# A change to a kernel

A Trainium2 kernel in raw Bass. Each change is traced through the code before it is run; then its result is given, and at the end why.

## The inputs

From the reference program:

~~~python
D_MODEL = 2048
BATCH = 1
SEQ = 256
DEPTH = 1
BRANCH_W = D_MODEL // 2
N_BRANCHES = 3
CONV_A_WIDTH = 31
ATT_PATTERNS = ((128, 1), (512, 4), (2048, 16))
ATT_GROUPS = len(ATT_PATTERNS)
ATT_HEADS = 8
ATT_HEAD_DIM = BRANCH_W // ATT_HEADS
ATT_W = ATT_GROUPS * ATT_HEADS * ATT_HEAD_DIM
ATT_BLOCK = 128
CONV_C_WIDTH = 3
OFF_Q = 2 * BRANCH_W
OFF_K = OFF_Q + ATT_W
OFF_V = OFF_K + ATT_W
OFF_C = OFF_V + ATT_W
OFF_G = OFF_C + 3 * BRANCH_W
N_IN = OFF_G + N_BRANCHES * D_MODEL
MOE_EXPERTS = 64
MOE_TOPK = 8
MOE_GROUPS = 8
MOE_TOPK_GROUPS = 4
MOE_FFN = D_MODEL // 8
MOE_SHARED_FFN = MOE_FFN
MOE_ROUTED_SCALE = 2.5
MOE_BLOCK = 128
LN_EPS = 1e-5
NEG_INF = -1e30
kernel_name = "hybrid_gated_conformer_dilated_shortconv_moe"
_drawn_inputs = setup_inputs
def setup_inputs(seed: int = 0) -> dict:
    key = jax.random.key(seed)
    ks = jax.random.split(key, 21)
    L, D, F = DEPTH, D_MODEL, MOE_FFN
    beta = (8.0 * DEPTH) ** -0.25
    def nrm(k, shape, scale):
        return jax.random.normal(k, shape, jnp.float32) * scale
    return {
        "x": nrm(ks[0], (BATCH, SEQ, D), 1.0),
        "w_in": nrm(ks[1], (L, D, N_IN), D ** -0.5),
        "conv_a_w": nrm(ks[2], (L, CONV_A_WIDTH, BRANCH_W), CONV_A_WIDTH ** -0.5),
        "conv_a_b": nrm(ks[3], (L, BRANCH_W), 0.01),
        "ln_a_g": 1.0 + nrm(ks[4], (L, BRANCH_W), 0.01),
        "ln_a_b": nrm(ks[5], (L, BRANCH_W), 0.01),
        "conv_c_w": nrm(ks[6], (L, CONV_C_WIDTH, BRANCH_W), CONV_C_WIDTH ** -0.5),
        "w_branch": nrm(ks[7], (L, N_BRANCHES, BRANCH_W, D), BRANCH_W ** -0.5),
        "w_out": nrm(ks[8], (L, D, D), D ** -0.5 * beta),
        "ln1_g": 1.0 + nrm(ks[9], (L, D), 0.01),
        "ln1_b": nrm(ks[10], (L, D), 0.01),
        "router_w": nrm(ks[11], (L, D, MOE_EXPERTS), D ** -0.5),
        "router_bias": nrm(ks[12], (L, MOE_EXPERTS), 0.01),
        "w_gate": nrm(ks[13], (L, MOE_EXPERTS, D, F), D ** -0.5),
        "w_up": nrm(ks[14], (L, MOE_EXPERTS, D, F), D ** -0.5),
        "w_down": nrm(ks[15], (L, MOE_EXPERTS, F, D), F ** -0.5 * beta),
        "ws_gate": nrm(ks[16], (L, D, MOE_SHARED_FFN), D ** -0.5),
        "ws_up": nrm(ks[17], (L, D, MOE_SHARED_FFN), D ** -0.5),
        "ws_down": nrm(ks[18], (L, MOE_SHARED_FFN, D), MOE_SHARED_FFN ** -0.5 * beta),
        "ln2_g": 1.0 + nrm(ks[19], (L, D), 0.01),
        "ln2_b": nrm(ks[20], (L, D), 0.01),
    }
def setup_inputs(seed=0):
    import zlib
    import numpy as np
    out = dict(_drawn_inputs(seed))
    spreads = {}
    factors = {'conv_a_b': 3.419, 'ln_a_g': 4.488, 'ln_a_b': 10.77, 'ln2_g': 33.893, 'ln2_b': 33.377}
    for name, (base, spread) in spreads.items():
        noise = np.random.default_rng([zlib.crc32(name.encode()), seed]).standard_normal(out[name].shape)
        drawn = base * np.exp(spread * noise) if base else spread * noise
        out[name] = __import__('jax').numpy.asarray(drawn.astype(out[name].dtype))
    for name, factor in factors.items():
        out[name] = (out[name] * factor).astype(out[name].dtype)
    return out
~~~

## The kernel

This version passes the check below. Parts that the changes do not touch are left out, as marked.

~~~python
from contextlib import ExitStack
import concourse.bass as bass
from concourse import mybir
P = 128
F32 = mybir.dt.float32
F32R = mybir.dt.float32r
I32 = mybir.dt.int32
U32 = mybir.dt.uint32
ACT = mybir.ActivationFunctionType
ALU = mybir.AluOpType
AX_X = mybir.AxisListType.X
KB = 1024
# ... lines 13 to 25 left out
RING = 6
# ... lines 27 to 29 left out
        self.ring = j % 4
        self.bank = j % 2
        self.half = j % 2
# ... lines 33 to 37 left out
def build(nc, x, w_in, conv_a_w, conv_a_b, ln_a_g, ln_a_b, conv_c_w, w_branch, w_out, ln1_g, ln1_b,
          router_w, router_bias, w_gate, w_up, w_down, ws_gate, ws_up, ws_down, ln2_g, ln2_b, out):
    DEPTH, D, N_IN = w_in.shape
    assert DEPTH == 1
    TOK = x.shape[1]
    TT = TOK // P
# ... lines 44 to 46 left out
    TAPS_A = conv_a_w.shape[1]
# ... lines 48 to 53 left out
    E = w_gate.shape[1]
    F = w_gate.shape[3]
    FT = F // P
    QUADS = E // 4
    ALPHA = float((2.0 * DEPTH) ** 0.25)
# ... lines 59 to 66 left out
    with ctx:
        base0 = -(-nc.sbuf_base // 32) * 32
        def at(name, shape, dt, kb):
            return nc.alloc_sbuf_tensor_at(name, shape, dt, offset=base0 + int(kb * KB))
        def sem(name):
            return ctx.enter_context(nc.semaphore(name))
# ... lines 73 to 123 left out
        acc = at("acc", [P, TT, D], F32, 144)
        ln_g = at("ln_g", [P, D], F32, 128)
        ln_b = at("ln_b", [P, D], F32, 136)
        ring = [at(f"ring{r}", [P, 2, 2048], F32, 16 * r) for r in range(RING)]
        h_hi = at("h_hi", [P, TT, D], F32R, 96)
        h_lo = at("h_lo", [P, TT, D], F32R, 112)
# ... lines 130 to 137 stand in the diff
        ln2_gt = at("ln2_gt", [P, D], F32, 136)
        ln2_bt = at("ln2_bt", [P, D], F32, 184)
        centred = at("centred", [P, TT, D], F32, 160)
# ... lines 141 to 148 left out
        extra = at("extra", [P, E], F32, 195.75)
# ... lines 150 to 172 left out
        before = at("before", [P, P], F32, 205.75)
        ps_proj = [nc.alloc_psum_tensor(f"ps_proj{r}", [P, 512], F32) for r in range(2)]
# ... lines 175 to 177 left out
        x_ring = turn_ring + [ps_t[:, 0:512], ps_t[:, 512:1024]]
        turned_p = [ps_s[0][:, 512:1024], ps_t[:, 0:768]]
        attended = [ps_t[:, 768:768 + P], ps_t[:, 768 + P:768 + 2 * P]]
# ... lines 181 to 187 stand in the diff
        quad_banks = [swing[1], ps_proj[0][:, :]] * 4
        rows_banks = [swing[1], ps_proj[1][:, :]] * 4
        job_banks = swing * 4
# ... lines 191 to 200 left out
        sh_down_v = ws_down.rearrange("e (t p) c -> e p t c", p=P)
        s_x = [sem(f"s_x{tt}") for tt in range(TT)]
        s_par, s_const, s_residue, s_turned, s_xhi, s_xlo = map(sem, (
            "s_par", "s_const", "s_residue", "s_turned", "s_xhi", "s_xlo"))
        s_raw = [sem(f"s_raw{r}") for r in range(2)]
        s_raw_first, s_hi_first, s_lo_first = map(sem, ("s_raw_first", "s_hi_first", "s_lo_first"))
        s_hi, s_lo, s_mm = map(sem, ("s_hi", "s_lo", "s_mm"))
        s_ev = [sem(f"s_ev{r}") for r in range(2)]
        s_scored, s_masked, s_exp, s_norm, s_pturn, s_pt, s_av, s_att = map(sem, (
            "s_scored", "s_masked", "s_exp", "s_norm", "s_pturn", "s_pt", "s_av", "s_att"))
        s_asig, s_glu, s_conv, s_asum, s_acent, s_asq, s_avar, s_astd, s_anorm, s_aout = map(sem, (
            "s_asig", "s_glu", "s_conv", "s_asum", "s_acent", "s_asq", "s_avar", "s_astd", "s_anorm", "s_aout"))
        s_main, s_wmain, s_summed, s_gsig, s_chsum, s_cbsum, s_wsum, s_osum = map(sem, (
            "s_main", "s_wmain", "s_summed", "s_gsig", "s_chsum", "s_cbsum", "s_wsum", "s_osum"))
        s_ctap, s_gated, s_added, s_brhi, s_brlo, s_mhi, s_mlo = map(sem, (
            "s_ctap", "s_gated", "s_added", "s_brhi", "s_brlo", "s_mhi", "s_mlo"))
        s_xr, s_lnp, s_var, s_std, s_scaled = map(sem, (
            "s_xr", "s_lnp", "s_var", "s_std", "s_scaled"))
        s_hturn, s_tokact, s_tokdve, s_hhi, s_hlo, s_rw, s_logit, s_score, s_chosen, s_count, s_counted, s_tab, s_bias = map(
            sem, ("s_hturn", "s_tokact", "s_tokdve", "s_hhi", "s_hlo", "s_rw", "s_logit", "s_score", "s_chosen", "s_count",
                  "s_counted", "s_tab", "s_bias"))
        s_tokturn, s_shgu, s_shsig, s_shhid, s_shturn, s_shht, s_shd, s_shacc = map(sem, (
# ... lines 223 to 228 stand in the diff
            "s_spread", "s_spreadt", "s_yhi", "s_ylo", "s_comb", "s_acc"))
        s_ln2p, s_done, s_turned_par, s_par_t, s_jobs, s_jobsel = map(sem, (
            "s_ln2p", "s_done", "s_turned_par", "s_par_t", "s_jobs", "s_jobsel"))
        s_stats, s_eps, s_rowchunk, s_yhic, s_yloc, s_mean, s_square, s_root, s_again, s_jobdone = map(sem, (
            "s_stats", "s_eps", "s_rowchunk", "s_yhic", "s_yloc", "s_mean", "s_square", "s_root", "s_again", "s_jobdone"))
        s_out = [sem(f"s_out{tt}") for tt in range(TT)]
        s_shifted = [sem(f"s_shifted{tt}") for tt in range(TT)]
        s_pool, s_dve = map(sem, ("s_pool", "s_dve"))
# ... lines 237 to 299 left out
        def stream(eng, per_unit, evacuate, after):
            prev = None
            for s in segs:
                def body(i, s=s, prev=prev):
                    for j in range(s["len"]):
                        u = Unit(s["base"], s["len"], i, j)
                        per_unit(s["name"], i, j, u)
                        if j >= 3:
                            if s["name"] == "out" and isinstance(i, int) and i == LAST_OUT:
                                for jj in (2, 3):
                                    evacuate(s["name"], i - 1, jj, Unit(s["base"], s["len"], i - 1, jj))
                            evacuate(s["name"], i, j - 3, Unit(s["base"], s["len"], i, j - 3))
                        elif s["name"] == "out" and isinstance(i, int) and i == LAST_OUT and j >= 1:
                            pass
                        elif not (isinstance(i, int) and i == 0):
                            jj = s["len"] + j - 3
                            evacuate(s["name"], i - 1, jj, Unit(s["base"], s["len"], i - 1, jj))
                        elif prev is not None:
                            jj = prev["len"] + j - 3
                            evacuate(prev["name"], prev["n"] - 1, jj, Unit(prev["base"], prev["len"], prev["n"] - 1, jj))
                        after(s["name"], i, j)
                body(0)
                if s["unroll"]:
                    for i in range(1, s["n"]):
                        body(i)
                elif s["name"] == "out":
                    with eng.Fori(1, s["n"] - 1) as i:
                        body(i)
                    body(s["n"] - 1)
                else:
                    with eng.Fori(1, s["n"]) as i:
                        body(i)
# ... lines 332 to 348 stand in the diff
            return isinstance(q, int) and q == QUADS - 1
        def job_count(eng):
            eng.wait_ge(s_jobs, 1)
            return eng.value_load(jobs[0:1, 0:1], min_val=0, max_val=MAX_JOBS)
        def evacuated(eng, name):
            for r in range(2):
                eng.wait_ge(s_ev[r], at_seg[name]["base"] // 2)
        def for_more_jobs(eng, n_jobs, job, then=None):
            with eng.If(n_jobs > 2):
                with eng.Fori(1, MAX_JOBS // 2) as i:
# ... lines 359 to 373 left out
        def _(sp):
            for tt in range(TT):
                sp.dma_start(x_rows[:, tt, :], x2[tt * P:(tt + 1) * P, :]).then_inc(s_x[tt], 16)
            def load_parameters():
                row = 0
                for v, k in ((conv_a_w[0, 0:16], 16), (conv_a_w[0, 16:TAPS_A], TAPS_A - 16), (conv_a_b, 1), (ln_a_g, 1),
                             (ln_a_b, 1), (conv_c_w[0], TAPS_C)):
                    sp.dma_start(par_rows[row:row + k, :], v).then_inc(s_par, 16)
                    row += k
            for s in segs:
                def body(i, s=s):
                    for c in range(s["len"] // 2):
                        u = Unit(s["base"], s["len"], i, 2 * c)
                        if is_first_unit(u):
                            whole = raw[u.raw][:, :].rearrange("p (t c) -> p t c", t=KT)
                            for h, landed in enumerate((s_raw_first, s_raw[u.raw])):
                                part = slice(h * (KT // 2), (h + 1) * (KT // 2))
                                sp.dma_start(whole[:, part, :], chunk(s["name"], i, c)[:, part, :]).then_inc(landed, 16)
                            continue
                        if not u.first:
                            sp.wait_ge(s_lo, u.n - 2)
                        if s["name"] == "gb" and c >= 4:
                            dst = raw[u.raw][:, :].rearrange("p (t c) -> p t c", t=CT)
                        else:
                            dst = raw[u.raw][:, :].rearrange("p (t c) -> p t c", t=KT)
                        sp.dma_start(dst, chunk(s["name"], i, c)).then_inc(s_raw[u.raw], 16)
                body(0)
                if s["name"] == "qk0":
                    load_parameters()
                with sp.Fori(1, s["n"]) as i:
                    body(i)
            for n, v in enumerate((sh_gate_v, sh_up_v)):
                sp.wait_ge(s_lo, units - 2 + 2 * n)
# ... lines 407 to 433 stand in the diff
            n_jobs = job_count(sp)
            load_job(0)
            for_more_jobs(sp, n_jobs, load_job)
            for tt in range(TT):
                for half in range(2):
                    cols = slice(half * (D // 2), (half + 1) * (D // 2))
                    sp.wait_ge(s_out[tt], half + 1)
                    sp.dma_start(out2[tt * P:(tt + 1) * P, cols], acc[:, tt, cols]).then_inc(s_done, 16)
            sp.wait_ge(s_done, 16 * 4)
        @block.gpsimd
        def _(pool):
# ... lines 445 to 460 left out
            for j in range(CT):
                pool.wait_ge(s_asig, j + 1)
                row = a_pad[:, j, TAPS_A - 1:]
                pool.tensor_tensor(row, row, a_sig[j % 2][:, :], ALU.mult).then_inc(s_glu, 1)
# ... lines 465 to 482 left out
            pool.dma_start(acc[:, :, :], x2.rearrange("(a p) c -> p a c", p=P)).then_inc(s_xr, 16)
# ... lines 484 to 494 left out
            pool.wait_ge(s_comb, 8 * QUADS)
# ... lines 496 to 498 left out
        def _(act):
            for n in range(8):
                act.wait_ge(s_turned, n + 1)
                tt, t = n // 4, n % 4 * 4
                nc.scalar.activation(x_hi[:, t:t + 4, tt * P:(tt + 1) * P],
                                     x_ring[n % 4].rearrange("p (t c) -> p t c", t=4), ACT.Copy).then_inc(s_xhi, 1)
# ... lines 505 to 563 left out
            def take_probs(half, head):
                for r in range(2):
# ... lines 566 to 569 left out
                    nc.scalar.activation(p_t[r][:, :, :],
                                         turned_p[r][:, 0:3 * (r + 1) * P].rearrange("p (a b) -> p a b", b=P),
                                         ACT.Copy).then_inc(s_pt, 1)
            def take_values(half, head):
                act.wait_ge(s_av, HALF * half + head + 1)
                for r in range(2):
                    nc.scalar.activation(branch[:, 1, HALF * half + head, r * P:(r + 1) * P], attended[r],
                                         ACT.Copy).then_inc(s_att, 1)
# ... lines 578 to 584 left out
            def after(name, i, j):
# ... lines 586 to 596 left out
                if not first and j >= 2 and name == "cb":
                    act.wait_ge(s_anorm, 1)
                    for c in range(4 * (j - 2), 4 * (j - 1)):
                        nc.scalar.activation(branch[:, 0, c, :], branch[:, 0, c, :], ACT.Silu,
                                             scale=par[:, c, TAPS_A + 1:TAPS_A + 2],
                                             bias=par[:, c, TAPS_A + 2:TAPS_A + 3]).then_inc(s_aout, 1)
                if name == "gb" and j == 6:
# ... lines 604 to 606 left out
                    nc.scalar.activation(branch_hi[:, :, :],
                                         branch[:, bass.ds(i // 2, 1), :, :].rearrange("p n t c -> p (n t) c"),
                                         ACT.Copy).then_inc(s_brhi, 1)
                if name == "out" and first and j < 3:
                    act.wait_ge(s_added, 20 + 2 * j)
                    for c in ((0, 1), (2,), (3,))[j]:
                        nc.scalar.activation(merged_hi[:, 4 * c:4 * c + 4, :], merged[:, 4 * c:4 * c + 4, :],
                                             ACT.Copy).then_inc(s_mhi, 1)
# ... lines 615 to 619 left out
            def turn_rows(tt):
                act.wait_ge(s_shifted[tt], 1)
                nc.scalar.activation(h_turn[:, tt, :].rearrange("p (t q) -> p t q", t=KT),
                                     acc[:, tt, :].rearrange("p (q t) -> p t q", t=KT), ACT.Copy).then_inc(s_hturn, 1)
            def take_tokens(n):
                act.wait_ge(s_tokturn, n + 1)
                tt, t = n // 4, n % 4 * 4
                nc.scalar.activation(xt[:, t:t + 4, tt * P:(tt + 1) * P],
                                     tok_bank[n].rearrange("p (t c) -> p t c", t=4), ACT.Copy).then_inc(s_tokact, 1)
            def round_rows(tt):
                act.wait_ge(s_hturn, tt + 1)
                nc.scalar.activation(h_hi[:, tt, :], h_turn[:, tt, :], ACT.Copy).then_inc(s_hhi, 1)
# ... lines 632 to 642 left out
            nc.scalar.activation(scores[:, :, :], swing[0][:, 0:TT * E].rearrange("p (a e) -> p a e", a=TT),
                                 ACT.Sigmoid).then_inc(s_score, 1)
            round_rows(1)
            def take_gathered(q, first, banks):
                for t in range(first, first + 4):
# ... lines 648 to 655 stand in the diff
            def take_hidden(p):
                act.wait_ge(s_hturned, p + 1)
                nc.scalar.activation(ht[:, :, :], swing[0][:, 0:F].rearrange("p (f c) -> p f c", f=FT),
                                     ACT.Copy).then_inc(s_ht, 1)
            def take_spread(n):
# ... lines 661 to 668 stand in the diff
            for tt in range(TT):
                act.wait_ge(s_unit if tt else s_shgu, tt + 1)
# ... lines 671 to 704 stand in the diff
                    act.wait_ge(s_gathered, job_tokens(i) + t + 1)
# ... lines 706 to 714 stand in the diff
            for_more_jobs(act, n_jobs, one_job)
            act.wait_ge(s_eps, 1)
            for tt in range(TT):
                act.wait_ge(s_mean, 1)
                nc.scalar.activation(square[:, :], acc[:, tt, :], ACT.Square, bias=minus_mean[:, tt:tt + 1],
                                     accum_out=squares[:, tt:tt + 1]).then_inc(s_square, 1)
                act.wait_ge(s_square, tt + 1)
                nc.scalar.activation(std[:, tt:tt + 1], squares[:, tt:tt + 1], ACT.Sqrt, scale=1.0 / D,
                                     bias=eps).then_inc(s_root, 1)
        @block.vector
        def _(dve):
# ... lines 726 to 731 left out
            for g in (1, 2):
                nc.vector.tensor_scalar(mask[:, g, :, :].rearrange("p a b -> p (a b)"), dist_mod[:, g - 1, :], 1.0,
                                        MASKED, ALU.min, ALU.mult).then_inc(s_residue, 1)
# ... lines 735 to 758 left out
            def evacuate(name, i, j, u):
# ... lines 760 to 819 left out
                elif name == "out":
                    if isinstance(i, int) and i == 0 and j == 0:
                        dve.wait_ge(s_xr, 16)
                    cols = acc[:, j % 2, bass.ds(512 * i + 2 * P * (j // 2), 2 * P)]
# ... lines 824 to 1052 left out
            def weights_of_slots(q, bank):
                dve.wait_ge(s_wmm, q + 1)
                for k in range(2):
                    for a in range(2):
                        rows = slice(a * SLOTS, (a + 1) * SLOTS)
                        parts = bank[rows, 8 * k:8 * k + 8].rearrange("p (h e) -> p e h", h=2)
                        nc.vector.tensor_reduce(slot_w[rows, k:k + 1], parts[:, 2 * k + a, :], AX_X, ALU.add
                                                ).then_inc(s_slotw, 1)
            def product(p, k):
# ... lines 1062 to 1064 left out
                nc.vector.scalar_tensor_tensor(out=hidden[:, :], in0=ps_proj[k][:, F:2 * F], scalar=slot_w[:, k:k + 1],
                                               in1=gate_sig[:, :], op0=ALU.mult, op1=ALU.mult).then_inc(s_hidden, 1)
            def take_rows(p, k):
                for half in range(2):
                    dve.wait_ge(s_yhi, 2 * p + half + 1)
                    cols = slice(half * 1024, (half + 1) * 1024)
                    nc.vector.tensor_tensor(y_lo[k][:, cols], y_half[half][:, :], y_hi[k][:, cols].bitcast(F32),
                                            ALU.subtract).then_inc(s_ylo, 1)
            def add_up(n, tt, banks):
                for c in range(4):
                    u = n + 4 * tt + c
                    dve.wait_ge(s_comb, u + 1)
                    cols = acc[:, tt, c * 512:(c + 1) * 512]
                    nc.vector.tensor_tensor(cols, banks[4 * tt + c], cols, ALU.add).then_inc(s_acc, 1)
            def select_job(i):
                dve.wait_ge(s_spread, QUADS + i)
                for a in range(2):
                    e = dve.value_load(job_expert[0:1, bass.ds(2 * i + a, 1)], min_val=0, max_val=E - 1)
                    first = dve.value_load(job_first[0:1, bass.ds(2 * i + a, 1)], min_val=0, max_val=TOK)
                    for tt in range(TT):
                        nc.vector.tensor_scalar(select[:, tt, a * SLOTS:(a + 1) * SLOTS],
                                                iota_slot[:, bass.ds(first, SLOTS)],
                                                slot_of[:, tt, bass.ds(e, 1)], None, ALU.is_equal).then_inc(s_jobsel, 1)
                    nc.vector.tensor_copy(quad_w[:, :, 0, a:a + 1], weight[:, :, bass.ds(e, 1)]).then_inc(s_jobsel, 1)
                    dve.wait_ge(s_jobsel, 8 * i + 4 * a + 3)
                    nc.vector.tensor_tensor(quad_w[:, :, 1, a:a + 1], weight[:, :, bass.ds(e, 1)],
                                            quad_w[:, :, 0, a:a + 1].bitcast(F32), ALU.subtract).then_inc(s_jobsel, 1)
            weights_of_tokens()
            select_quad(0, False)
            leave_rows(1)
            for tt in range(TT):
                dve.wait_ge(s_shsig, tt + 1)
# ... lines 1097 to 1121 stand in the diff
                    add_up(8 * (q - 1), 1, rows_banks)
                if is_last(q):
                    select_job(0)
                else:
                    select_quad(q + 1, True)
                take_rows(2 * q, 0)
# ... lines 1128 to 1134 stand in the diff
            dve.wait_ge(s_acc, 8 * (QUADS - 1))
            for tt in range(TT):
                add_up(8 * (QUADS - 1), tt, rows_banks)
            nc.vector.memset(eps, LN_EPS).then_inc(s_eps, 1)
            for c in range(4):
                dve.wait_ge(s_yhic, c + 1)
                cols = slice(c * 512, (c + 1) * 512)
                nc.vector.tensor_tensor(y_lo[0][:, cols], y_bank[c], y_hi[0][:, cols].bitcast(F32),
                                        ALU.subtract).then_inc(s_yloc, 1)
            dve.wait_ge(s_acc, 8 * QUADS)
            for tt in range(TT):
                for c in range(4):
                    n = 4 * tt + c
                    cols = acc[:, tt, c * 512:(c + 1) * 512]
                    dve.wait_ge(s_comb, 8 * QUADS + n + 1)
                    nc.vector.tensor_tensor_reduce(cols, last_bank[n % 4], cols, 1.0, 0.0, ALU.add, ALU.add,
                                                   chunk_sum[:, tt, c:c + 1]).then_inc(s_acc, 1)
            def one_job(i):
                select_job(i)
                dve.wait_ge(s_wmm, QUADS + i + 1)
                for a in range(2):
                    rows = slice(a * SLOTS, (a + 1) * SLOTS)
                    parts = swing[0][rows, 0:8].rearrange("p (h e) -> p e h", h=2)
                    nc.vector.tensor_reduce(slot_w[rows, 0:1], parts[:, a, :], AX_X, ALU.add).then_inc(s_slotw, 1)
                dve.wait_ge(s_slotw, 4 * (QUADS + 1) + 2 * i)
                product(PAIRS + i, 0)
                for half in range(2):
                    dve.wait_ge(s_yhi, 2 * (PAIRS + i - 1) + half + 1)
                    cols = slice(half * 1024, (half + 1) * 1024)
                    nc.vector.tensor_tensor(y_lo[0][:, cols], y_half[half][:, :], y_hi[0][:, cols].bitcast(F32),
                                            ALU.subtract).then_inc(s_ylo, 1)
                dve.wait_ge(s_acc, 8 * (QUADS + i))
                for tt in range(TT):
                    add_up(8 * (QUADS + i), tt, job_banks)
                dve.wait_ge(s_acc, 8 * (QUADS + i + 1))
# ... lines 1170 to 1175 left out
            dve.wait_ge(s_acc, 8 * (QUADS + 1))
            step(nc.vector.tensor_reduce(row_total, chunk_sum, AX_X, ALU.add))
            nc.vector.tensor_scalar(minus_mean, row_total, -1.0 / D, None, ALU.mult).then_inc(s_mean, 1)
# ... lines 1179 to 1182 left out
            for tt in range(TT):
# ... lines 1184 to 1186 left out
                for half in range(2):
                    cols = slice(half * (D // 2), (half + 1) * (D // 2))
                    nc.vector.scalar_tensor_tensor(out=acc[:, tt, cols], in0=centred[:, tt, cols], scalar=rstd[:, tt:tt + 1],
                                                   in1=ln2_bt[:, cols], op0=ALU.mult, op1=ALU.add).then_inc(s_out[tt], 1)
        @block.tensor
        def _(pe):
# ... lines 1193 to 1219 left out
            def multiply(name, i, j, u):
# ... lines 1221 to 1235 left out
                if w:
                    if j == 8:
                        pe.wait_ge(s_brlo, i + 1)
                    for half in range(2):
                        sums = wide_out(u)[:, half, :, :]
                        cols = slice(half * P, (half + 1) * P)
# ... lines 1242 to 1354 left out
            def turn_tokens(tt):
                pe.wait_ge(s_shifted[tt], 1)
                rows = acc[:, tt, :].rearrange("p (q t) -> p t q", t=KT)
                for n in range(4 * tt, 4 * tt + 4):
# ... lines 1359 to 1361 left out
                    ins.then_inc(s_tokturn, 1)
# ... lines 1363 to 1382 left out
            pe.wait_ge(s_w[0], 16)
# ... lines 1384 to 1388 left out
            shared_in(0, 1).then_inc(s_unit, 1)
            pe.wait_ge(s_chosen, 1)
            pe.wait_ge(s_tab, 2)
            count = lambda k: swing[1][:, k * E:(k + 1) * E]
# ... lines 1393 to 1396 left out
            pe.matmul(count(2), ones[:, :], chosen[:, 1, :], start=False, stop=True).then_inc(s_count, 1)
            pe.wait_ge(s_w[1], 16)
            shared_in(1, 0).then_inc(s_shgu, 1)
            shared_in(1, 1).then_inc(s_unit, 1)
            def gather_part(q, first, n, banks):
                for t in range(first, first + n):
                    if t >= 2:
                        pe.wait_ge(s_xt, 8 * q + t - 1)
# ... lines 1405 to 1417 left out
            pe.wait_ge(s_hlo, 2)
            gather_part(0, 0, 4, first_banks)
            pe.wait_ge(s_shhid, 2)
            pe.wait_ge(s_xt, 3)
            for f in range(FT):
                for tt in range(TT):
                    ins = pe.transpose(swing[0][:, f * TOK + tt * P:f * TOK + (tt + 1) * P],
                                       sh_hidden[tt][:, f * P:(f + 1) * P], ident[:, :])
# ... lines 1426 to 1456 stand in the diff
                    ins = pe.transpose(swing[0][:, f * P:(f + 1) * P], hidden[:, f * P:(f + 1) * P], ident[:, :])
                ins.then_inc(s_hturned, 1)
            def turn_select(k, tt, bank):
                return pe.transpose(bank[:, k * TOK + tt * P:k * TOK + (tt + 1) * P],
                                    select[:, tt, k * P:(k + 1) * P].bitcast(F32), ident[:, :])
            def turn_selects(bank):
                for k in range(2):
# ... lines 1464 to 1477 stand in the diff
                for c in range(4):
                    for a in range(2):
                        ins = pe.matmul(y_bank[c][a * SLOTS:(a + 1) * SLOTS, :], ht[:, f, a * SLOTS:(a + 1) * SLOTS],
                                        w[:, a, c * 512:(c + 1) * 512], start=(f == 0), stop=(f == FT - 1))
                    if by_chunk and j == 5 and c < 3:
                        ins.then_inc(s_rowchunk, 1)
                ins.then_inc(s_unit, 1)
            def combine(n, tt, pairs, banks):
                for c in range(4):
                    u = n + 4 * tt + c
                    if 4 * tt + c >= 2:
                        pe.wait_ge(s_acc, u - 1)
                    i = 0
                    for k in range(pairs):
                        for y in (y_hi[k], y_lo[k]):
                            ins = pe.matmul(banks[4 * tt + c], spread_t[:, k, tt * P:(tt + 1) * P], y[:, c * 512:(c + 1) * 512],
# ... lines 1494 to 1514 stand in the diff
                    combine(8 * (q - 1), 1, 2, rows_banks)
# ... lines 1516 to 1530 stand in the diff
                    pe.wait_ge(s_select, 4 * (q + 2))
                if is_first(q):
                    pe.wait_ge(s_spreadt, 1)
                gather_part(q + 1, 0, 4, quad_banks)
                pe.wait_ge(s_spreadt, q + 1)
                turn_hidden(p)
                gather_part(q + 1, 4, 4, quad_banks)
# ... lines 1538 to 1550 stand in the diff
            combine(8 * (QUADS - 1), 0, 2, rows_banks)
            turn_hidden(PAIRS)
            combine(8 * (QUADS - 1), 1, 2, rows_banks)
            pe.wait_ge(s_ht, PAIRS + 1)
            for tt in range(TT):
# ... lines 1556 to 1562 stand in the diff
                for c in range(4):
                    n = 4 * tt + c
                    pe.wait_ge(s_yloc, c + 1)
                    if n >= 4:
                        pe.wait_ge(s_acc, 8 * QUADS + n - 3)
# ... lines 1568 to 1571 left out
            def one_job(i):
                p = PAIRS + i
                pe.wait_ge(s_acc, 8 * (QUADS + i))
                pe.wait_ge(s_jobsel, 8 * (i + 1))
                for t in range(4):
                    if t >= 2:
                        pe.wait_ge(s_xt, job_tokens(i) + t - 1)
                    for b in range(4):
                        c = (4 * t + b) * P
                        for n, (h, tt) in enumerate(((h_hi, 0), (h_hi, 1), (h_lo, 0), (h_lo, 1))):
                            ins = pe.matmul(swing[t % 2][:, b * P:(b + 1) * P], h[:, tt, c:c + P],
                                            select[:, tt, 0:P], start=(n == 0), stop=(n == 3))
                    ins.then_inc(s_gathered, 1)
                pe.wait_ge(s_xt, job_tokens(i) + 4)
                for tt in range(TT):
                    ins = pe.matmul(swing[0][:, 0:8], select[:, tt, 0:P], quad_w[:, tt, :, :],
                                    start=(tt == 0), stop=(tt == TT - 1))
                ins.then_inc(s_wmm, 1)
                for tt in range(TT):
                    ins = turn_select(0, tt, swing[1])
# ... lines 1592 to 1602 stand in the diff
                for tt in range(TT):
                    combine(8 * (QUADS + i), tt, 1, job_banks)
            for_more_jobs(pe, n_jobs, one_job)
_INS = ['x', 'w_in', 'conv_a_w', 'conv_a_b', 'ln_a_g', 'ln_a_b', 'conv_c_w', 'w_branch', 'w_out', 'ln1_g', 'ln1_b',
# ... lines 1607 to 1626 left out
~~~

## The check

Each version is built for the chip and then run in the instruction-level simulator with its race detector on. The run must end, and the outputs must be finite and agree with the reference within bounds. A version can fail by a data race, a semaphore race, a deadlock, NaN or inf, wrong values, a read of memory that it has not written, or a refusal by the build. The simulator fills memory that was never written with NaN and refuses most reads of bytes that still belong to an earlier tile.

## Change 1, to the kernel above

~~~diff
--- before.py
+++ after.py
@@ -130,8 +130,9 @@
         h_turn = at("h_turn", [P, TT, D], F32, 176)
         y_hi = [at(f"y_hi{r}", [P, D], F32R, 128 + 8 * r) for r in range(2)]
         y_lo = [at(f"y_lo{r}", [P, D], F32R, 176 + 8 * r) for r in range(2)]
-        sh_ht = at("sh_ht", [P, FT, TOK], F32, 140)
-        sh_hidden = [at(f"sh_hidden{r}", [P, F], F32, 142 + r) for r in range(2)]
+        sh_ht = [at(f"sh_ht{f}", [P, TOK], F32, kb) for f, kb in ((0, 192), (1, 197.5))]
+        sh_hidden = [at(f"sh_hidden{r}", [P, F], F32, 203.5 + r) for r in range(2)]
+        first_gates = [at("first_gate0", [P, 2, 2048], F32, 128), at("first_gate1", [P, 2, 2048], F32, 176)]
         rw = at("rw", [P, KT, E], F32, 198.5)
         job_table = at("job_table", [P, MAX_JOBS, E], F32, 136)
         xt = at("xt", [P, KT, TOK], F32, 160)
@@ -181,7 +182,7 @@
         y_bank = [ps_s[c // 2][:, c % 2 * 512:(c % 2 + 1) * 512] for c in range(4)]
         y_half = [ps_s[0], ps_s[1]]
         swing = [ps_t[:, 0:512], ps_t[:, 512:1024]]
-        shared_bank = [ps_proj[0][:, :], ps_proj[1][:, :], swing[0], swing[1]]
+        shared_bank = [ps_proj[0][:, :], ps_proj[1][:, :], swing[1], swing[0]] + y_bank
         tok_bank = swing[:1] + y_bank[2:] + swing[1:] + y_bank
         last_bank = swing + [ps_proj[0][:, :], ps_proj[1][:, :]]
         first_banks = [swing[(t if t < 4 else t + 1) % 2] for t in range(8)]
@@ -223,6 +224,7 @@
             "s_tokturn", "s_shgu", "s_shsig", "s_shhid", "s_shturn", "s_shht", "s_shd", "s_shacc"))
         s_w = [sem(f"s_w{r}") for r in range(RING)]
         s_jobw = [sem(f"s_jobw{r}") for r in range(RING)]
+        s_first_gate = [sem(f"s_first_gate{j}") for j in range(2)]
         s_unit, s_select, s_gathered, s_xt, s_wmm, s_slotw, s_sig, s_hidden, s_hturned, s_ht = map(sem, (
             "s_unit", "s_select", "s_gathered", "s_xt", "s_wmm", "s_slotw", "s_sig", "s_hidden", "s_hturned", "s_ht"))
         s_spread, s_spreadt, s_yhi, s_ylo, s_comb, s_acc = map(sem, (
@@ -332,17 +334,24 @@
                 prev = s
         LAST_OUT = KT // 4 - 1
         last_order = (0, 2, 1, 3)
-        N_SHARED = 3
         PAIRS = E // 2
-        def unit_slot(j):
-            return (N_SHARED + j) % RING
-        def unit_loads(p, j):
-            return p + (N_SHARED + j) // RING + 1
-        def quads(eng, body):
-            body(0)
-            with eng.Fori(1, QUADS - 1) as q:
-                body(q)
-            body(QUADS - 1)
+        QUAD_SHARED = 5
+        def unit_number(p, j, extra):
+            return 6 * p + j + extra
+        def unit_slot(j, extra):
+            return (j + extra) % RING
+        def unit_loads(p, j, extra):
+            return p + (j + extra) // RING + 1
+        def is_first_gate(p, j):
+            return isinstance(p, int) and p == 0 and j < 2
+        def quads(eng, body, shared_down):
+            body(0, 0)
+            with eng.Fori(1, QUAD_SHARED) as q:
+                body(q, 0)
+            shared_down()
+            with eng.Fori(QUAD_SHARED, QUADS - 1) as q:
+                body(q, 1)
+            body(QUADS - 1, 1)
         def is_first(q):
             return isinstance(q, int) and q == 0
         def is_last(q):
@@ -407,27 +416,39 @@
                 sp.dma_start(ring[n][:, :, :].rearrange("p a m -> p (a m)"),
                              v[0:1, :, :].rearrange("e p m -> (e p) m")).then_inc(s_w[n], 16)
             sp.wait_ge(s_mm, units)
-            sp.dma_start(ring[2][:, :, :], sh_down_v[0]).then_inc(s_w[2], 16)
             def pair_source(j, e):
                 if j < 4:
                     return (gate_v, up_v)[j // 2][e, :, bass.ds(j % 2 * 2048, 2048)]
                 return down_v[e, :, bass.ds(j - 4, 1), :].rearrange("e p t c -> e p (t c)")
-            def load_quad(q):
+            def load_quad(q, extra):
                 for k in range(2):
                     p = 2 * q + k
                     for j in range(6):
-                        n = N_SHARED + 6 * p + j
+                        if is_first_gate(p, j):
+                            continue
+                        n = unit_number(p, j, extra)
                         if not (isinstance(n, int) and n < RING):
                             sp.wait_ge(s_unit, n - RING + 1)
-                        r = unit_slot(j)
+                        r = unit_slot(j, extra)
                         sp.dma_start(ring[r][:, :, :], pair_source(j, bass.ds(2 * p, 2)).rearrange("e p m -> p e m")
                                      ).then_inc(s_w[r], 16)
-            quads(sp, load_quad)
+                        if isinstance(n, int) and n in (RING - 1, RING):
+                            f = n - RING + 1
+                            if f == 0:
+                                sp.wait_ge(s_shifted[1], 1)
+                            else:
+                                sp.wait_ge(s_hlo, 2)
+                            sp.dma_start(first_gates[f][:, :, :], pair_source(f, bass.ds(0, 2)).rearrange("e p m -> p e m")
+                                         ).then_inc(s_first_gate[f], 16)
+            def load_shared_down():
+                sp.wait_ge(s_unit, 12 * QUAD_SHARED - RING + 1)
+                sp.dma_start(ring[0][:, :, :], sh_down_v[0]).then_inc(s_w[0], 16)
+            quads(sp, load_quad, load_shared_down)
             def load_job(i):
                 e = [sp.value_load(job_expert[0:1, bass.ds(2 * i + a, 1)], min_val=0, max_val=E - 1) for a in range(2)]
                 for j in range(6):
-                    sp.wait_ge(s_unit, N_SHARED + 6 * (PAIRS + i) + j - RING + 1)
-                    r = unit_slot(j)
+                    sp.wait_ge(s_unit, unit_number(PAIRS + i, j, 1) - RING + 1)
+                    r = unit_slot(j, 1)
                     for a in range(2):
                         sp.dma_start(ring[r][:, a, :], pair_source(j, bass.ds(e[a], 1)).rearrange("e p m -> (e p) m")
                                      ).then_inc(s_jobw[r], 16)
@@ -648,8 +669,8 @@
                     act.wait_ge(s_gathered, 8 * q + t + 1)
                     nc.scalar.activation(xt[:, 2 * t:2 * t + 2, :].rearrange("p a c -> p (a c)"), banks[t],
                                          ACT.Copy).then_inc(s_xt, 1)
-            def silu(p, k):
-                act.wait_ge(s_unit, N_SHARED + 6 * p + 4)
+            def silu(p, k, extra):
+                act.wait_ge(s_unit, unit_number(p, 4, extra))
                 if not (isinstance(p, int) and p == 0):
                     act.wait_ge(s_hidden, p)
                 nc.scalar.activation(gate_sig[:, :], ps_proj[k][:, 0:F], ACT.Silu).then_inc(s_sig, 1)
@@ -661,8 +682,8 @@
                 act.wait_ge(s_spread, n + 1)
                 nc.scalar.activation(spread_t[:, :, :], swing[int(is_first(n))].rearrange("p (k c) -> p k c", k=2),
                                      ACT.Copy).then_inc(s_spreadt, 1)
-            def take_rows(p, k):
-                act.wait_ge(s_unit, N_SHARED + 6 * (p + 1))
+            def take_rows(p, k, extra):
+                act.wait_ge(s_unit, unit_number(p + 1, 0, extra))
                 for half in range(2):
                     nc.scalar.activation(y_hi[k][:, half * 1024:(half + 1) * 1024], y_half[half][:, :],
                                          ACT.Copy).then_inc(s_yhi, 1)
@@ -671,34 +692,38 @@
                 nc.scalar.activation(sh_hidden[tt][:, :], ps_proj[tt][:, 0:F], ACT.Silu).then_inc(s_shsig, 1)
             take_gathered(0, 0, first_banks)
             act.wait_ge(s_shturn, 1)
-            nc.scalar.activation(sh_ht[:, :, :], swing[0].rearrange("p (f c) -> p f c", f=FT), ACT.Copy).then_inc(s_shht, 1)
+            for f in range(FT):
+                nc.scalar.activation(sh_ht[f][:, :], swing[0][:, f * TOK:(f + 1) * TOK], ACT.Copy).then_inc(s_shht, 1)
             take_gathered(0, 4, first_banks)
-            def quad(q):
-                silu(2 * q, 0)
+            for tt in range(TT):
+                act.wait_ge(s_tokturn, 4 * (tt + 1))
+                nc.scalar.activation(acc[:, tt, :], acc[:, tt, :], ACT.Copy, scale=ALPHA).then_inc(s_scaled, 1)
+            def quad(q, extra):
+                silu(2 * q, 0, extra)
                 if is_first(q):
                     take_spread(q)
                 take_hidden(2 * q)
                 if not is_first(q):
                     take_spread(q)
-                take_rows(2 * q, 0)
-                silu(2 * q + 1, 1)
+                take_rows(2 * q, 0, extra)
+                silu(2 * q + 1, 1, extra)
                 take_gathered(q + 1, 0, quad_banks)
                 take_hidden(2 * q + 1)
                 take_gathered(q + 1, 4, quad_banks)
-                take_rows(2 * q + 1, 1)
-            quads(act, quad)
+                take_rows(2 * q + 1, 1, extra)
+            quads(act, quad, lambda: None)
             n_jobs = job_count(act)
             def job_spread(i, bank):
                 act.wait_ge(s_spread, QUADS + i + 1)
                 nc.scalar.activation(spread_t[:, 0, :], bank[:, 0:TOK], ACT.Copy).then_inc(s_spreadt, 1)
-            silu(PAIRS, 0)
+            silu(PAIRS, 0, 1)
             take_hidden(PAIRS)
             job_spread(0, swing[0])
             for c in range(4):
                 if c < 3:
                     act.wait_ge(s_rowchunk, c + 1)
                 else:
-                    act.wait_ge(s_unit, N_SHARED + 6 * (PAIRS + 1))
+                    act.wait_ge(s_unit, unit_number(PAIRS + 1, 0, 1))
                 nc.scalar.activation(y_hi[0][:, c * 512:(c + 1) * 512], y_bank[c], ACT.Copy).then_inc(s_yhic, 1)
             def one_job(i):
                 for t in range(4):
@@ -706,9 +731,9 @@
                     nc.scalar.activation(xt[:, 4 * t:4 * t + 4, 0:2 * SLOTS], swing[t % 2].rearrange("p (a c) -> p a c", a=4),
                                          ACT.Copy).then_inc(s_xt, 1)
                 job_spread(i, swing[1])
-                silu(PAIRS + i, 0)
+                silu(PAIRS + i, 0, 1)
                 take_hidden(PAIRS + i)
-                act.wait_ge(s_unit, N_SHARED + 6 * (PAIRS + i + 1))
+                act.wait_ge(s_unit, unit_number(PAIRS + i + 1, 0, 1))
                 for half in range(2):
                     nc.scalar.activation(y_hi[0][:, half * 1024:(half + 1) * 1024], y_half[half][:, :],
                                          ACT.Copy).then_inc(s_yhi, 1)
@@ -1097,25 +1122,21 @@
                 nc.vector.tensor_tensor(sh_hidden[tt][:, :], ps_proj[tt][:, F:2 * F], sh_hidden[tt][:, :],
                                         ALU.mult).then_inc(s_shhid, 1)
             weights_of_slots(0, swing[1])
-            dve.wait_ge(s_hturn, 2)
-            dve.wait_ge(s_shd, 1)
-            for c in range(4):
-                cols = acc[:, 1, c * 512:(c + 1) * 512]
-                nc.vector.scalar_tensor_tensor(out=cols, in0=cols, scalar=ALPHA, in1=shared_bank[c],
-                                               op0=ALU.mult, op1=ALU.add).then_inc(s_shacc, 1)
-            dve.wait_ge(s_unit, N_SHARED)
-            for half in range(2):
-                cols = acc[:, 0, half * 1024:(half + 1) * 1024]
-                nc.vector.scalar_tensor_tensor(out=cols, in0=cols, scalar=ALPHA, in1=y_half[half][:, :],
-                                               op0=ALU.mult, op1=ALU.add).then_inc(s_shacc, 1)
-            dve.wait_ge(s_shacc, 6)
-            def quad(q):
+            def add_shared():
+                dve.wait_ge(s_acc, 8 * (QUAD_SHARED - 1))
+                for n in range(8):
+                    dve.wait_ge(s_shd, n + 1)
+                    cols = acc[:, n // 4, n % 4 * 512:(n % 4 + 1) * 512]
+                    nc.vector.tensor_tensor(cols, shared_bank[n], cols, ALU.add).then_inc(s_shacc, 1)
+                dve.wait_ge(s_shacc, 8)
+            def quad(q, extra):
                 dve.wait_ge(s_slotw, 4 * (q + 1))
                 product(2 * q, 0)
                 if is_first(q):
                     count_jobs()
                     job_tables()
                 else:
+                    dve.wait_ge(s_scaled, 2)
                     if not (isinstance(q, int) and q == 1):
                         dve.wait_ge(s_acc, 8 * (q - 1))
                     add_up(8 * (q - 1), 0, rows_banks)
@@ -1128,7 +1149,7 @@
                 product(2 * q + 1, 1)
                 weights_of_slots(q + 1, swing[0])
                 take_rows(2 * q + 1, 1)
-            quads(dve, quad)
+            quads(dve, quad, add_shared)
             n_jobs = job_count(dve)
             dve.wait_ge(s_slotw, 4 * (QUADS + 1))
             product(PAIRS, 0)
@@ -1426,31 +1447,37 @@
             ins.then_inc(s_shturn, 1)
             pe.wait_ge(s_xt, 4)
             gather_part(0, 4, 1, first_banks)
-            pe.wait_ge(s_shht, 1)
+            pe.wait_ge(s_shht, 2)
             gather_part(0, 5, 3, first_banks)
             pe.wait_ge(s_xt, 7)
             slot_weights(swing[1])
-            pe.wait_ge(s_w[2], 16)
-            for tt in (1, 0):
-                for c in range(4):
-                    if tt and c == 2:
-                        pe.wait_ge(s_xt, 8)
-                    elif tt and c == 3:
-                        pe.wait_ge(s_slotw, 4)
+            def shared_down():
+                pe.wait_ge(s_w[0], 16 * unit_loads(2 * QUAD_SHARED, 0, 0))
+                pe.wait_ge(s_xt, 8 * (QUAD_SHARED + 1))
+                pe.wait_ge(s_hidden, 2 * QUAD_SHARED)
+                for n in range(8):
+                    tt, cols = n // 4, slice(n % 4 * 512, (n % 4 + 1) * 512)
+                    if n == 3:
+                        pe.wait_ge(s_slotw, 4 * (QUAD_SHARED + 1))
+                    elif n == 4:
+                        pe.wait_ge(s_yhi, 4 * QUAD_SHARED)
+                        pe.wait_ge(s_ylo, 4 * QUAD_SHARED)
                     for f in range(FT):
-                        ins = pe.matmul(shared_bank[c] if tt else y_bank[c], sh_ht[:, f, tt * P:(tt + 1) * P],
-                                        ring[2][:, f, c * 512:(c + 1) * 512], start=(f == 0), stop=(f == FT - 1))
-                ins.then_inc(s_shd if tt else s_unit, 1)
-            def gate_up(p, j, k, landed, count):
+                        ins = pe.matmul(shared_bank[n], sh_ht[f][:, tt * P:(tt + 1) * P], ring[0][:, f, cols],
+                                        start=(f == 0), stop=(f == FT - 1))
+                    ins.then_inc(s_shd, 1)
+                pe.nop().then_inc(s_unit, 1)
+            def gate_up(p, j, k, extra, landed, count):
                 pe.wait_ge(landed, count)
-                w = ring[unit_slot(j)]
+                w = first_gates[j] if is_first_gate(p, j) else ring[unit_slot(j, extra)]
                 for t in range(KT // 2):
                     for a in range(2):
                         ins = pe.matmul(ps_proj[k][a * SLOTS:(a + 1) * SLOTS, j // 2 * F:(j // 2 + 1) * F],
                                         xt[:, j % 2 * (KT // 2) + t, (2 * k + a) * SLOTS:(2 * k + a + 1) * SLOTS],
                                         w[:, a, t * F:(t + 1) * F], start=(j % 2 == 0 and t == 0),
                                         stop=(j % 2 == 1 and t == KT // 2 - 1))
-                ins.then_inc(s_unit, 1)
+                if not is_first_gate(p, j):
+                    ins.then_inc(s_unit, 1)
             def turn_hidden(p):
                 pe.wait_ge(s_hidden, p + 1)
                 for f in range(FT):
@@ -1464,14 +1491,12 @@
                     for tt in range(TT):
                         ins = turn_select(k, tt, bank)
                 ins.then_inc(s_spread, 1)
-            def down(p, j, landed, count, by_chunk=False, more=False):
+            def down(p, j, extra, landed, count, by_chunk=False, more=False):
                 pe.wait_ge(landed, count)
-                w = ring[unit_slot(j)]
+                w = ring[unit_slot(j, extra)]
                 if j == 4:
                     pe.wait_ge(s_ht, p + 1)
-                    if isinstance(p, int) and p == 0:
-                        pe.wait_ge(s_shacc, 6)
-                    else:
+                    if not (isinstance(p, int) and p == 0):
                         pe.wait_ge(s_yhi, 2 * (p - more))
                         pe.wait_ge(s_ylo, 2 * (p - more))
                 f = j - 4
@@ -1494,21 +1519,25 @@
                                             start=(i == 0), stop=(i == 2 * pairs - 1))
                             i += 1
                     ins.then_inc(s_comb, 1)
-            def quad(q):
+            def quad(q, extra):
                 p = 2 * q
                 pe.wait_ge(s_xt, 8 * (q + 1))
-                if is_first(q):
-                    pe.wait_ge(s_shacc, 4)
-                else:
+                if extra:
+                    pe.wait_ge(s_shacc, 8)
+                if not is_first(q):
                     pe.wait_ge(s_hidden, p - 1)
                 for j in range(4):
-                    gate_up(p, j, 0, s_w[unit_slot(j)], 16 * unit_loads(p, j))
+                    if is_first_gate(p, j):
+                        gate_up(p, j, 0, extra, s_first_gate[j], 16)
+                    else:
+                        gate_up(p, j, 0, extra, s_w[unit_slot(j, extra)], 16 * unit_loads(p, j, extra))
                 if not is_first(q):
                     pe.wait_ge(s_slotw, 4 * (q + 1))
                     pe.wait_ge(s_yhi, 2 * p)
                     pe.wait_ge(s_ylo, 2 * p)
                     combine(8 * (q - 1), 0, 2, rows_banks)
                 if is_first(q):
+                    pe.wait_ge(s_slotw, 4)
                     turn_selects(swing[1])
                 turn_hidden(p)
                 if not is_first(q):
@@ -1516,15 +1545,13 @@
                     pe.wait_ge(s_ht, p + 1)
                     turn_selects(swing[0])
                 for j in (4, 5):
-                    down(p, j, s_w[unit_slot(j)], 16 * unit_loads(p, j))
+                    down(p, j, extra, s_w[unit_slot(j, extra)], 16 * unit_loads(p, j, extra))
                 p = 2 * q + 1
-                if is_first(q):
-                    pe.wait_ge(s_shacc, 4)
-                else:
+                if not is_first(q):
                     pe.wait_ge(s_hidden, p - 1)
                     pe.wait_ge(s_acc, 8 * q)
                 for j in range(4):
-                    gate_up(p, j, 1, s_w[unit_slot(j)], 16 * unit_loads(p, j))
+                    gate_up(p, j, 1, extra, s_w[unit_slot(j, extra)], 16 * unit_loads(p, j, extra))
                 if is_last(q):
                     pe.wait_ge(s_jobsel, 8)
                 else:
@@ -1538,13 +1565,13 @@
                 pe.wait_ge(s_ht, p + 1)
                 slot_weights(swing[0])
                 for j in (4, 5):
-                    down(p, j, s_w[unit_slot(j)], 16 * unit_loads(p, j))
-            quads(pe, quad)
+                    down(p, j, extra, s_w[unit_slot(j, extra)], 16 * unit_loads(p, j, extra))
+            quads(pe, quad, shared_down)
             n_jobs = job_count(pe)
             pe.wait_ge(s_xt, 8 * (QUADS + 1))
             pe.wait_ge(s_hidden, PAIRS - 1)
             for j in range(4):
-                gate_up(PAIRS, j, 0, s_jobw[unit_slot(j)], 32)
+                gate_up(PAIRS, j, 0, 1, s_jobw[unit_slot(j, 1)], 32)
             pe.wait_ge(s_slotw, 4 * (QUADS + 1))
             pe.wait_ge(s_yhi, 2 * PAIRS)
             pe.wait_ge(s_ylo, 2 * PAIRS)
@@ -1556,7 +1583,7 @@
                 ins = turn_select(0, tt, swing[0])
             ins.then_inc(s_spread, 1)
             for j in (4, 5):
-                down(PAIRS, j, s_jobw[unit_slot(j)], 32, True)
+                down(PAIRS, j, 1, s_jobw[unit_slot(j, 1)], 32, True)
             pe.wait_ge(s_spreadt, QUADS + 1)
             pe.wait_ge(s_acc, 8 * QUADS)
             for tt in range(TT):
@@ -1592,11 +1619,11 @@
                 ins.then_inc(s_spread, 1)
                 pe.wait_ge(s_hidden, p)
                 for j in range(4):
-                    gate_up(p, j, 0, s_jobw[unit_slot(j)], 32 * (i + 1))
+                    gate_up(p, j, 0, 1, s_jobw[unit_slot(j, 1)], 32 * (i + 1))
                 pe.wait_ge(s_slotw, 4 * (QUADS + 1) + 2 * i)
                 turn_hidden(p)
                 for j in (4, 5):
-                    down(p, j, s_jobw[unit_slot(j)], 32 * (i + 1), more=True)
+                    down(p, j, 1, s_jobw[unit_slot(j, 1)], 32 * (i + 1), more=True)
                 pe.wait_ge(s_yhi, 2 * p)
                 pe.wait_ge(s_ylo, 2 * p)
                 pe.wait_ge(s_spreadt, QUADS + i + 1)
~~~

### Trace

1. Hunks in order.
- Allocations: `sh_ht` splits into two 1 KB tiles at 192 and 197.5. `sh_hidden` moves to 203.5 and 204.5. The new `first_gates` take 16 KB each at 128 and 176.
- `shared_bank` becomes eight banks: two `ps_proj`, `swing[1]`, `swing[0]`, four `y_bank`.
- Two `s_first_gate` semaphores are added.
- Unit numbering gains `extra`. `quads` splits at `QUAD_SHARED = 5`, with `shared_down` between the loops.
- SP: loads of units 0 and 1 go to `first_gates`, and `load_shared_down` fills `ring[0]`.
- ACT: `s_shht` counts to 2, and `acc` is scaled by ALPHA with `s_scaled`.
- DVE: the early shared add goes, replaced by `add_shared` after quad 4.
- PE: `shared_down` moves after quad 4 and ends in a `nop` that increments `s_unit`. Several `s_shacc` waits go, and one `s_slotw` wait is added.
- Jobs use `extra` 1.

2. Unit counts. `shared_in(0, 1)` and `shared_in(1, 1)` give `s_unit` 2. The two first gates skip `ins.then_inc(s_unit, 1)`. So p=0, j=2 brings 3, j=3 brings 4, and pair p with j brings 6p+j+1. `silu(0, 0, 0)` waits for 4, which is right. Pair 9 ends at 60. The nop makes 61, and pair 10's four gates make 65, which `unit_number(10, 4, 1)` asks for. After pair 31 the value is 193. Job load j=0 waits for 188, the completion of p=31, j=0 in the same slot 1. Counts close.

3. Ring counts. Slot 0 gets one shared gate load, then p=1..9, ten loads in all. The shared down load is the eleventh, and `unit_loads(10, 0, 0)` is 11. With `extra` 1, p=10, j=0 is the eleventh load of slot 1 and j=5 is the twelfth of slot 0; the formula gives 11 and 12. The first trip also fits: n=6 waits for `s_unit` 1 and n=7 for 2, which are the ends of the shared gate and up.

4. Do the first-gate loads block anything? SP issues n=2..5, waits on `s_shifted[1]`, loads gate 0, then takes n=6 after `s_unit` 1, waits on `s_hlo` 2 and loads gate 1. The PE's shared matmuls and the `h_lo` work come before quad 0 and need neither tile. No cycle appears.

5. What shares bytes with `first_gates`? Tile 0 covers 128 to 144: `ln_g`, `ln_b`, `y_hi` and `job_table`. Tile 1 covers 176 to 192: `h_turn` and `y_lo`. `job_tables()` runs after `product(0, 0)`, hence after `silu(0, 0, 0)` saw `s_unit` 4. Matmuls complete in order, so both first gates have been read. `y_hi` and `y_lo` come later still. `turn_rows` treats `s_shifted[tt]` as complete at 1, and `s_hlo` 2 should follow the `h_turn` reads. The producers of those counts are left out, as are the neighbours of the small tiles at 192 to 205.5.

6. Is scaling `acc` on ACT safe? It waits for `s_tokturn` 4 and 8, so the PE has read the rows. ACT's own `turn_rows` reads are over, since `round_rows` waits on `s_hturn`. DVE's first add waits `dve.wait_ge(s_scaled, 2)`. `s_scaled` is an old name whose other uses, if any, are left out. On printed lines it is ordered.

7. Removed waits in quad 0. `ps_proj` is free because the PE waited for `s_shhid` 2. `turn_selects(swing[1])` now has `pe.wait_ge(s_slotw, 4)`. `swing[0]` is free at `s_xt` 8. `sh_ht` is read off `swing[0]` in two halves, and `pe.wait_ge(s_shht, 2)` precedes the next `swing[0]` gather. `y_bank` no longer holds a shared result at p=0, so nothing remains to wait for there.

8. Banks in `shared_down`. `s_xt` 48 frees `swing[1]` and `ps_proj[0]` from quad 5's gathers. `s_hidden` 10 frees `ps_proj[1]`. The combine of quad 3 was added by `s_acc` 32, awaited in quad 4's second pair. `s_slotw` 24 frees `swing[0]`, and `s_yhi` and `s_ylo` 20 free `y_bank`. DVE follows `s_shd` bank by bank, and the PE re-enters behind `s_shacc` 8. No bank conflict.

9. Deadlock in the middle? `s_yhi` 20 needs `s_unit` 60, given by pair 9. `load_shared_down` needs 55, given by pair 9's j=0. DVE needs `s_acc` 32 from quads 1 to 4. All producers run ahead of their waits.

10. What guards the reuse of `ring[0]` after `shared_down`? The readers are eight groups of matmuls on `ring[0][:, f, cols]`; each group's last matmul increments `s_shd`. The release is `pe.nop().then_inc(s_unit, 1)`. The writer is SP's load for p=10, j=5: n=66, slot (5+1)%6=0, which waits for `s_unit` 61. Its earlier loads n=61..65 wait for 56..60, already met, since PE's wait for `s_yhi` 20 implies 60.

11. So 61 comes from the nop alone, because pair 10's gates stand behind `s_shacc` 8. The Trainium skill, on PSUM and sequencer instructions, says a nop is executed by the sequencer, which waits only for earlier instructions to be dispatched; an increment on a trailing nop is not a completion signal, and it belongs on the producing matmul.

12. Does another wait cover it? After `shared_down`'s last PE wait, on `s_ylo` before n=4, groups n=4..7 follow back to back and then the nop, with no wait between. SP waits on neither `s_shd` nor `s_shacc`. `s_shacc` 8 orders DVE and later PE work, not the queue of SP. The DMA into `ring[0]` is thus not ordered after the last matmul reads of `ring[0][:, f, 1536:2048]`. DMA latency would probably hide the overlap in bytes, but it is not an order. Whether the race detector treats a PE nop as following matmul completion is not visible.

13. Weighing. Counts, slots, banks and cycles close. The exposed access is the reload of `ring[0]` for n=66 against the tail of the shared down matmuls, released only by a nop. The forecast is a data race there. The main doubt is a simulator that retires the nop in order behind the matmuls, in which case the version would likely pass; unseen neighbours of the moved tiles are a smaller doubt.

Verdict before the run: it fails with a data race (chance of passing: 46 in 100).

### Result

The version failed with a data race.

~~~text
RaceCondition: Single-core race (core 0)
WRITE(ring0_88) without proper synchronization with prior op READ(ring0_88) which is PE instruction #8170, but this WRITE is only synchronized with PE instructions through #8161. The current op is SDMA packets on HWDGE queue of SP (qSPDynamicHW) engines 0,1,2,3,4,5,6,7,8,9,10,11,12,13,14,15 (#177 on engine 0).
Prior Instruction I-10265 :  PE Matmult wait:S[s_ylo]>=20 out=[dt.float32@ps_s0_set:[[1024, 128], [1, 512]]] in=[dt.float32@ring0_88_set:[[4096, 128], [1, 512]], dt.float32@sh_ht0_101_set+128:[[256, 128], [1, 128]]] start_tensor_calc=True stop_tensor_calc=False tile_size=(128, 128) tile_position=(0, 0) 
Current Instruction I-623 :  SP DMACopy out=[dt.float32@ring0_88_set:[[4096, 128], [2048, 2], [1, 2048]], R64[SP_bcreg0_lo:SP_bcreg0_hi]] in=[dt.float32@in_w_down_dram_set:R[SP_tmp_621][[2048, 128], [524288, 2], [1, 2048]], R64[SP_bcreg0_lo:SP_bcreg0_hi]] queue=qSPDynamicHW mode=Copy oob_is_err=True cce_op=AluOpType.bypass single_packet=False ant_dge_precooked=True  update:S[s_w0]+=16
~~~

## Trying a fix

Steps 10 to 12 found this fault. The WRITE of `ring0` is n=66, and PE #8170 is the n=4, f=0 read behind `s_ylo` 20, uncovered by the nop's `s_unit` 61. The final matmul has to supply that increment, with DVE's last wait following it.

~~~diff
--- before.py
+++ after.py
@@ -1126,5 +1126,8 @@
                 dve.wait_ge(s_acc, 8 * (QUAD_SHARED - 1))
                 for n in range(8):
-                    dve.wait_ge(s_shd, n + 1)
+                    if n < 7:
+                        dve.wait_ge(s_shd, n + 1)
+                    else:
+                        dve.wait_ge(s_unit, 12 * QUAD_SHARED + 1)
                     cols = acc[:, n // 4, n % 4 * 512:(n % 4 + 1) * 512]
                     nc.vector.tensor_tensor(cols, shared_bank[n], cols, ALU.add).then_inc(s_shacc, 1)
@@ -1466,6 +1469,5 @@
                         ins = pe.matmul(shared_bank[n], sh_ht[f][:, tt * P:(tt + 1) * P], ring[0][:, f, cols],
                                         start=(f == 0), stop=(f == FT - 1))
-                    ins.then_inc(s_shd, 1)
-                pe.nop().then_inc(s_unit, 1)
+                    ins.then_inc(s_shd if n < 7 else s_unit, 1)
             def gate_up(p, j, k, extra, landed, count):
                 pe.wait_ge(landed, count)
~~~

The last matmul, n=7, now brings `s_unit` to 61, so SP's n=66 load follows every shared read of `ring[0]`. DVE waits for 61 before it adds bank 7; increment 62 stands behind `s_shacc` 8, so that wait has no semaphore race. Later unit counts are unchanged and `s_shd` ends at 7, with no other printed reader. The remaining risk is a later fault in the moved tiles or in the second loop. Chance of passing: 86 in 100.

The patched version passed the check.

The pass confirms that `s_unit` 61 from the n=7 matmul orders SP's refill after all the shared reads, and that DVE may take bank 7 on it. It cures the fault, adds no wait and gives up nothing of the change. That the final matmul has to supply the increment to `s_unit` was too strict: with the failing version's `s_shd` 8 on that same matmul, SP could have waited for `s_shd` 8 before n=66. No other printed place releases a slot from a nop. The message does not name the loop trip, so n=66 is read off the code. The patched version was not run on a chip.

## Why change 1 failed

The Trainium skill's PSUM page states the deciding rule: a nop's increment can fire once earlier instructions are dispatched, while one attached to a matmul fires when that matmul completes, and matmuls complete in program order.

Before the change, `ins.then_inc(s_shd if tt else s_unit, 1)` put the release of `ring[2]` on the last shared matmul that read it. By the same page the early increment is possible on a chip, so weights could be overwritten while being read.

The trace in hindsight. Steps 10 to 12 decided it. The recounts hold: 60 after pair 9, 55 for the shared load, 193 after pair 31, 188 for the first job load, eleven and twelve loads. The list in step 5 is incomplete: `ln2_gt` at 136 and `ln2_bt` at 184 also share bytes with `first_gates`; the message names neither. Step 12 picked out the tail columns 1536:2048; the reported read is earlier, on columns 0:512, inside the groups n=4..7 it named.

The result settles the doubt in steps 12 and 13: the checker does not take a PE nop as following the matmuls. Step 5 rested on left-out producers and neighbours; the patched version keeps those tiles, and it passed the same check.

To carry over. When a ring slot's release moves to a new block of matmuls, check that the increment the refilling DMA waits for follows the last matmul that reads the slot, for example on that matmul, on a later matmul or on a drain behind it, and does not sit on a nop with no wait or drain between. If that increment is taken from another semaphore, recount that semaphore's waiters.
